# HGRN2 and pooling layer with a top-4 mixture-of-experts block

A Trainium2 kernel in raw Bass, and a series of changes to it. Each change is traced through the code, then its result is given.

The kernel runs one layer on 256 tokens: a front half with recurrent heads and pooling, then a 32-expert block that handles experts two at a time, 16 pairs in 8 bodies of two. The sync queue streams weights through a 16-slot `ring`. Its first 14 entries are the front weights and every pair then takes 24 chunks, so `landed[slot]` counts arrivals and `ring_read` counts entries that the tensor engine has finished with. For a pair the tensor engine computes gate, up and down products into PSUM banks 0-1, 2-3 and 4-5, gathers the next pair's tokens into banks 6-7, and combines the result through `gtT`. The vector and scalar engines clamp, gate, copy and add from those banks, and named semaphores order every hand-over. If an expert has more than 64 tokens, three more passes run under `If(over > 0)`.

## The inputs

The reference program's inputs, by name, type and shape:

~~~text
x: float32 [1, 256, 1024]
norm1_g: float32 [1, 1024]
w_in: float32 [1, 1024, 2560]
hgrn_lb: float32 [2, 512]
hgrn_norm_g: float32 [1, 128]
pool_w: float32 [1, 4, 128, 128]
pool_scale: float32 [1, 512]
w_out: float32 [1, 1024, 1024]
norm2_g: float32 [1, 1024]
router_w: float32 [1, 1024, 32]
router_b: float32 [1, 32]
w_gate: float32 [1, 32, 1024, 1024]
b_gate: float32 [1, 32, 1024]
w_up: float32 [1, 32, 1024, 1024]
b_up: float32 [1, 32, 1024]
w_down: float32 [1, 32, 1024, 1024]
b_down: float32 [1, 32, 1024]
norm_f_g: float32 [1024]
~~~

## The kernel

This version passes the check below. Parts that the changes do not touch are left out, as marked.

~~~python
from contextlib import ExitStack
import numpy as np
import concourse.bass as bass
from concourse import mybir
ALU = mybir.AluOpType
ACT = mybir.ActivationFunctionType
AX = mybir.AxisListType
F32 = mybir.dt.float32
I32 = mybir.dt.int32
U32 = mybir.dt.uint32
P = 128
D = 1024
SEQ = 256
T = SEQ // P
KC = D // P
HALF = 512
NH = D // HALF
HEADS = 4
CHUNK = 64
LEVELS = (128, 64, 32, 16, 8, 4, 2, 1)
SMALL = 32
WINDOWS = (2, 4, 8, 16)
E = 32
TOPK = 4
SLOTS = 64
PASSES = SEQ // SLOTS
PAIRS = E // 2
BODIES = PAIRS // 2
ROWS = 2
RING = 16
QUARTERS = KC // ROWS
CPP = 3 * QUARTERS * 2
FRONT = 14
AHEAD = 1
LIMIT = 7.0
ALPHA = 1.702
EPS = 1e-6
TAB = PASSES * E + 2
def layer_constants():
    t = np.arange(P)
    parts = {
# ... lines 42 to 44 left out
        "slot": np.tile(np.arange(SLOTS), (P, 1)),
        "expert": np.tile(np.arange(E), (P, 1)),
# ... lines 47 to 52 left out
    parts["short"] = np.tile(np.concatenate([n / np.minimum(np.arange(1, w + 1), n) for n in WINDOWS]), (P, 1))
# ... lines 54 to 58 left out
def hybrid_hgrn2_pool_moe(nc, A, out):
# ... lines 60 to 64 left out
    with ExitStack() as ctx:
        sems = {}
        def sem(name):
            if name not in sems:
                sems[name] = ctx.enter_context(nc.semaphore(name))
            return sems[name]
        def sb(name, shape, dt=F32):
            return ctx.enter_context(nc.sbuf_tensor(name, shape, dt))
        bank = [ctx.enter_context(nc.psum_tensor(f"bank{i}", [P, HALF], F32)) for i in range(8)]
# ... lines 74 to 80 left out
        def view(n):
            at[0] += n
            return work[:, at[0] - n:at[0]]
# ... lines 84 to 100 left out
        at[0] = 0
        xsT = [view(KC * P).rearrange("p (c s) -> p c s", c=KC) for _ in range(2)]
        bias = view(D)
        at[0] = 2048 + 4096
        gt, sg, up, yy, spare = (view(D) for _ in range(5))
        actT = view(D).rearrange("p (c s) -> p c s", c=KC)
        gtT = view(T * P)
        pick = view(T * P).rearrange("p (t s) -> p t s", t=T)
        pickg = view(T * P).rearrange("p (t s) -> p t s", t=T)
        parts = work[:, 5120:5120 + T * P].rearrange("p (t s) -> p t s", t=T)
        assert at[0] <= 13056
        which = which_rows[:]
        def small(name, n, dt=F32):
            return sb(name, [P, n], dt)
        g1, g2 = small("g1", KC), small("g2", KC)
        lbr = sb("lbr", [P, 2, HEADS])
        lb, oml = small("lb", HEADS), small("oml", HEADS)
        pool_w = sb("pool_w_sb", [P, HEADS, P])
        pool_s, hnorm = small("pool_s", HEADS), small("hnorm", 1)
# ... lines 120 to 139 left out
        def const(name):
            a, n = const_at[name]
            return consts[:, a:a + n]
        ident, before, ones, thrice = const("ident"), const("before"), const("ones"), const("thrice")
        slot_no, expert_no = const("slot"), const("expert")
        masks = const("masks").rearrange("p (l t) -> p l t", t=SMALL)
        short = const("short").rearrange("p (g t) -> p g t", g=len(WINDOWS))
        landed = [sem(f"landed{s}") for s in range(RING)]
        ring_read = sem("ring_read")
        def slot_of(i, j):
            return (FRONT + CPP * i + j) % RING
        def row_by_row(q):
            return q >= 2 * CPP - 2
        def landed_at(n, i, j):
            turns = (FRONT + CPP * i + j) // RING + (slot_of(i, j) >= FRONT)
            return 16 * turns + n * (16 * 2 * CPP // RING)
        BACK = FRONT - RING + 1
        aside = ((19, (gt, sg)), (21, (up, yy)), (26, (actT.rearrange("p c s -> p (c s)"),
                                                       xsT[1].rearrange("p c s -> p (c s)"))),
                 (33, (work[:, 3072:4096], work[:, 4096:5120])), (40, (work[:, 5120:6144], spare)))
        def chunk(pair, j):
            w = A[("w_gate", "w_up", "w_down")[j // (2 * QUARTERS)]]
            c = ROWS * (j % (2 * QUARTERS) // 2)
            return w[0, pair * 2 + j % 2].rearrange("(c p) n -> p c n", p=P)[:, c:c + ROWS, :]
        def load_aside(eng, k):
            j, rows = aside[k]
            for c in range(ROWS):
                eng.dma_start(rows[c], chunk(j // CPP, j % CPP)[:, c, :]).then_inc(sem(f"aside_in{k}"), 16)
        def from_aside(eng, k):
            j, rows = aside[k]
            eng.wait_ge(sem(f"aside_in{k}"), 16 * ROWS)
            eng.wait_ge(ring_read, AHEAD + j + BACK)
            for c in range(ROWS):
                ins = eng.tensor_copy(ring[:, slot_of(0, j), c], rows[c])
            ins.then_inc(landed[slot_of(0, j)], 16)
        def aside_used(eng, k):
            j = aside[k][0]
            eng.wait_ge(landed[slot_of(0, j)], landed_at(0, 0, j))
        def w_out_half(s):
            return ring[:, 2 * s:2 * s + 2].rearrange("p s c n -> p (s c) n")
        def front_block(s):
            return ring[:, 2 * s:2 * s + 2].rearrange("p s c n -> p (s c n)").rearrange("p (c n) -> p c n", c=KC)
        def overflowed(eng):
            eng.wait_ge(sem("flag_ready"), 1)
            return eng.value_load(flag[0:1, 0:1], min_val=0, max_val=1)
        def product_done(eng, name, b, s):
            if b == 0:
                eng.wait_ge(sem(name), 1)
            else:
                eng.wait_ge(ring_read, AHEAD + 2 * s + 2)
        def lvl(b, half):
            return b.rearrange("p (n two h) -> p n two h", two=2, h=half)
        block = ctx.enter_context(nc.Block())
        @block.sync
        def _(sp):
            for t in range(T):
                sp.dma_start(x[:, t, :], x_dram[:, t, :]).then_inc(sem(f"x_in{t}"), 16)
            for s, col in enumerate((1, 0, 2, 4, 3)):
                if s:
                    sp.dma_start(front_block(s), w_in[:, :, col * HALF:(col + 1) * HALF]).then_inc(sem(f"front_in{s}"), 16)
                    continue
                for h in range(2):
                    r = slice(h * HALF // 2, (h + 1) * HALF // 2)
                    sp.dma_start(front_block(s)[:, :, r],
                                 w_in[:, :, col * HALF:(col + 1) * HALF][:, :, r]).then_inc(sem(f"front_in0_{h}"), 16)
            for s, h in ((5, 1), (6, 0)):
                sp.dma_start(w_out_half(s), w_out[:, 4 * h:4 * h + 4, :]).then_inc(sem(f"front_in{s}"), 16)
            def fill(i, j, src):
                slot, q = slot_of(i, j), CPP * i + j
                if not row_by_row(q):
                    sp.dma_start(ring[:, slot], src).then_inc(landed[slot], 16)
                    return
                sp.dma_start(ring[:, slot, 0], src[:, 0, :]).then_inc(landed[slot], 16)
                last_rows.append((slot, src))
                if q == 2 * CPP - 1:
                    for e, (s, rows) in enumerate(last_rows[-2:]):
                        sp.dma_start(ring[:, s, 1], rows[:, 1, :]).then_inc(sem(f"last_row{e}"), 16)
            last_rows = []
            first = [j for j, _ in aside]
            for q in range(2 * CPP):
                if q not in first:
                    if q + BACK > 0:
                        sp.wait_ge(ring_read, AHEAD + q + BACK)
                    fill(q // CPP, q % CPP, chunk(q // CPP, q % CPP))
            def load(n, i, pair):
                p = n * 2 + i
                for j in range(CPP):
                    w = A[("w_gate", "w_up", "w_down")[j // (2 * QUARTERS)]]
                    c = ROWS * (j % (2 * QUARTERS) // 2)
                    e = sp.snap(pair * 2 + j % 2)
                    src = w[0, e].rearrange("(c p) n -> p c n", p=P)[:, c:c + ROWS, :]
                    sp.wait_ge(ring_read, AHEAD + p * CPP + j + BACK)
                    fill(i, j, src)
            with sp.Fori(1, BODIES) as n:
                for i in range(2):
                    load(n, i, n * 2 + i)
            over = overflowed(sp)
            with sp.If(over > 0):
                with sp.Fori(1, PASSES) as c:
                    with sp.Fori(0, BODIES) as n:
                        for i in range(2):
                            load(c * BODIES + n, i, n * 2 + i)
            for t in range(T):
                for nh in range(NH):
                    r = slice(nh * HALF, (nh + 1) * HALF)
                    sp.wait_ge(sem("out_ready"), T * t + nh + 1)
                    sp.dma_start(out_dram[:, t, r], x[:, t, r]).then_inc(sem("out_sent"), 16)
            sp.wait_ge(sem("out_sent"), 16 * T * NH)
        @block.gpsimd
        def _(pool):
# ... lines 250 to 256 left out
            def rsqrt(o, i, n, name):
                for t in range(T):
                    pool.wait_ge(sem(f"{name}_mean"), t + 1)
                    pool.tensor_tensor(o[:, n * t:n * (t + 1)], i[:, n * t:n * (t + 1)], expo[:, 0:n],
                                       ALU.pow).then_inc(sem(f"{name}_rstd"), 1)
# ... lines 262 to 268 left out
        def _(act):
            def dma(dst, src, name):
                act.dma_start(dst, src, allow_slow_non_contiguous=True).then_inc(sem(name), 16)
            act.wait_ge(sem("expo_set"), 1)
            act.activation(expo2[:], expo[:], ACT.Square).then_inc(sem("squared"), 1)
# ... lines 274 to 289 left out
            for b in range(2):
                product_done(act, "f_done", b, 0)
                act.activation(fs[:, b * HALF:(b + 1) * HALF], bank[4 + b][:], ACT.Sigmoid).then_inc(sem("f_sig"), 1)
            act.wait_ge(sem("k_ready"), 1)
            act.activation(fs, fs, ACT.Ln).then_inc(sem("logf_ready"), 1)
            for b in range(2):
                product_done(act, "q_done", b, 1)
                act.activation(lv[0][:, b * HALF:(b + 1) * HALF], bank[6 + b][:], ACT.Sigmoid).then_inc(sem("q_sig"), 1)
            def level_exp(n):
                act.wait_ge(sem("diff_ready"), n + 1)
                act.activation(lv[n % 4], lv[n % 4], ACT.Exp).then_inc(sem("decay_ready"), 1)
# ... lines 301 to 357 left out
            def pair_steps(n, i, pair):
                p = n * 2 + i
                act.wait_ge(sem("gt_ready"), p * 2 + 2)
                act.wait_ge(sem("gated"), AHEAD + p)
                act.activation(sg, gt, ACT.Sigmoid, scale=ALPHA).then_inc(sem("sg_ready"), 1)
                aside_used(act, 2)
                act.wait_ge(sem("combined"), AHEAD + p * 4)
                act.wait_ge(sem("gtT_done"), p + 1)
                act.copy(gtT, bank[0][:, 0:T * P]).then_inc(sem("gtT_ready"), 1)
                for h in range(2):
                    act.wait_ge(sem("actT_done"), p * 2 + h + 1)
                    act.copy(actT[:, 4 * h:4 * h + 4, :], bank[h][:].rearrange("p (c s) -> p c s", c=4)).then_inc(sem("actT_ready"), 1)
                act.wait_ge(sem("half_done"), p * 3 + 3)
                act.copy(yy[:, 0:HALF], bank[4][:]).then_inc(sem("y0_ready"), 1)
# ... lines 372 to 375 left out
            with act.If(over > 0):
                with act.Fori(1, PASSES) as c:
                    with act.Fori(0, BODIES) as n:
                        for i in range(2):
                            pair_steps(c * BODIES + n, i, n * 2 + i)
                act.wait_ge(sem("added"), AHEAD + PASSES * PAIRS * 4)
            for q in range(T * NH):
                act.wait_ge(sem("added"), AHEAD + PAIRS * 4 - T * NH + q + 1)
                t, r = q % T, slice(q // T * HALF, (q // T + 1) * HALF)
                act.activation((gt, sg)[t][:, r], x[:, t, r], ACT.Square,
                               accum_out=ssc[:, NH * t + q // T:NH * t + q // T + 1]).then_inc(sem("normf_sum"), 1)
        @block.tensor
        def _(pe):
            def mm(o, l, r, first, last):
                return pe.matmul(o, l, r, start=first, stop=last)
            def turn(rows, t, h, b0, name):
                for c in range(4):
                    ins = pe.transpose(bank[b0 + 2 * t + h][:, c * P:(c + 1) * P],
                                       rows[:, t, (4 * h + c) * P:(4 * h + c + 1) * P], ident)
                    if c == 2 and b0 == 0 and t == 0 and h == 0:
                        ins.then_inc(ring_read, AHEAD)
                ins.then_inc(sem(name), 1)
            def keep_clock(n, b, operand):
                for _ in range(n):
                    mm(bank[b][:, 0:P], operand, operand, True, True)
# ... lines 401 to 403 left out
            for h in range(2):
                for t in range(T):
                    pe.wait_ge(sem("hn_ready"), t + 1)
                    turn(hn, t, h, 0, "hT_done")
            def columns_first(s, b0, name, between=None):
                w = front_block(s)
                if s:
                    pe.wait_ge(sem(f"front_in{s}"), 16)
                for m in range(HEADS):
# ... lines 413 to 416 left out
                    for c in range(KC):
                        if s == 0 and m == 0 and c % 4 == 0:
                            pe.wait_ge(sem("hT_ready"), 2 + 2 * (c // 4))
                        if c == KC - 1 and m == HEADS - 1:
                            ins.then_inc(ring_read, 1)
                        ins = mm(bank[b0 + m // 2][:, m % 2 * SEQ:(m % 2 + 1) * SEQ], w[:, c, m * P:(m + 1) * P],
                                 hT[:, c, :], c == 0, c == KC - 1)
                    if m % 2:
                        ins.then_inc(ring_read if m == HEADS - 1 else sem(name), 1)
            def tokens_first(s, name):
                w = front_block(s)
                pe.wait_ge(sem(f"front_in{s}"), 16)
                for t in range(T):
                    for c in range(KC):
                        if c == KC - 1 and t == T - 1:
                            ins.then_inc(ring_read, 1)
                        ins = mm(bank[t][:], hT[:, c, t * P:(t + 1) * P], w[:, c, :], c == 0, c == KC - 1)
                    ins.then_inc(ring_read if t == T - 1 else sem(name), 1)
            def score(n):
                half = LEVELS[n] if n < len(LEVELS) else 0
# ... lines 437 to 483 left out
            pe.wait_ge(sem("diag_ready"), 4)
            for t in range(T):
                for h in range(HEADS):
                    o = bank[6 + t][:, h * P:(h + 1) * P]
                    v_h = [vv[:, u, h * P:(h + 1) * P] for u in range(T)]
                    ins = mm(o, scT[:, h * T + t, :], v_h[t], True, t == 0)
                    if t:
                        ins = mm(o, scX[:, h, :], v_h[0], False, True)
                ins.then_inc(sem("o_done"), 1)
            def w_out_rows(t, nh, s, between=None):
                rows, c0 = w_out_half(s), 4 if s == 5 else 0
                for c in range(4):
                    if t == T - 1 and nh == NH - 1 and c == 3:
                        ins.then_inc(ring_read, 1)
                    if c == 1 and between:
                        between()
                    ins = mm(bank[2 * t + nh][:], ocT[:, c0 + c, t * P:(t + 1) * P],
                             rows[:, c, nh * HALF:(nh + 1) * HALF], s == 5 and c == 0, s == 6 and c == 3)
                return ins
            pe.wait_ge(sem("front_in5"), 16)
            pe.wait_ge(sem("gg_ready"), 2)
            for nh in range(NH):
                pe.wait_ge(sem("pooled_ready"), 4)
                w_out_rows(0, nh, 5)
            for t in range(T):
# ... lines 509 to 514 left out
            for nh in range(NH):
                ins = w_out_rows(1, nh, 5)
            ins.then_inc(ring_read, 1)
            pe.wait_ge(sem("front_in6"), 16)
            pe.wait_ge(sem("heads_ready"), HEADS)
            for nh in range(NH):
                w_out_rows(0, nh, 6).then_inc(sem("proj_done"), 1)
            w_out_rows(1, 0, 6).then_inc(sem("proj_done"), 1)
            def bias_rows(i, m, b0, halves=range(NH)):
                for nh in halves:
                    mm(bank[b0 + nh][:], which[m * E:(m + 1) * E, i, :],
                       bias[m * E:(m + 1) * E, nh * HALF:(nh + 1) * HALF], True, False)
            def route(t):
                for c in range(KC):
                    if c % 4 == 0:
                        pe.wait_ge(sem("hT2_ready"), 2 * t + c // 4 + 1)
                    g = c % 4
                    ins = mm(bank[2 + t][g * E:(g + 1) * E, 0:P], router[:, c, :], hT[:, c, t * P:(t + 1) * P],
                             c < 4, c >= 4)
                ins.then_inc(sem("parts_done"), 1)
            def turn_logits(t):
                pe.wait_ge(sem("parts_ready"), t + 1)
                mm(bank[2 + t][:, P:P + E], parts[:, t, :], thrice, True, True).then_inc(sem("logits_done"), 1)
            def bias_rows(i, m, b0, halves=range(NH)):
                for nh in halves:
                    mm(bank[b0 + nh][:], which[m * E:(m + 1) * E, i, :],
                       bias[m * E:(m + 1) * E, nh * HALF:(nh + 1) * HALF], True, False)
            for q in range(3):
                pe.wait_ge(sem("mixed"), q + 1)
                turn(x, q // 2, q % 2, 4, "hT2_done")
            route(0)
            w_out_rows(1, 1, 6, lambda: turn_logits(0)).then_inc(ring_read, 1)
            pe.wait_ge(sem("which_ready"), 1)
            pe.wait_ge(sem("bias_in"), 48)
            bias_rows(0, 0, 0, (0,))
            pe.wait_ge(sem("mixed"), 4)
            turn(x, 1, 1, 4, "hT2_done")
            bias_rows(0, 0, 0, (1,))
            route(1)
            keep_clock(1, 6, ones)
            turn_logits(1)
            pe.wait_ge(sem("chosen_ready"), 1)
            mm(bank[4][:, 0:E], before, chosen[:, 0, :], True, True)
            mm(bank[4][:, E:2 * E], ones, chosen[:, 0, :], True, False)
            keep_clock(6, 6, ones)
            pe.wait_ge(sem("chosen_ready"), 2)
            mm(bank[4][:, E:2 * E], before, chosen[:, 1, :], False, True).then_inc(sem("pos_done"), 1)
            mm(bank[5][:, 0:E], ones, chosen[:, 0, :], True, False)
            mm(bank[5][:, 0:E], ones, chosen[:, 1, :], False, True).then_inc(sem("count_done"), 1)
            keep_clock(2, 6, ones)
            def gather():
                for c in range(KC):
                    for t in range(T):
                        ins = mm(bank[6 + c // 4][:, c % 4 * P:(c % 4 + 1) * P], hn[:, t, c * P:(c + 1) * P],
                                 pick[:, t, :], t == 0, t == T - 1)
                    if c % 4 == 3:
                        ins.then_inc(sem("gathered"), 1)
            pe.wait_ge(sem("pick_ready"), 1)
            pe.wait_ge(sem("rows_ready"), 2)
            gather()
            def product(n, i, m, b0, lhs, operand, mid=None):
                if m:
                    bias_rows(i, m, b0)
                for k in range(QUARTERS):
                    j = 2 * QUARTERS * m + 2 * k
                    for e in range(2):
                        pe.wait_ge(landed[slot_of(i, j + e)], landed_at(n, i, j + e))
                    if k % 2 == 0:
                        operand(k // 2)
                    if k == 2 and mid:
                        mid()
                    rows = range(ROWS * k, ROWS * (k + 1))
                    order = [(nh, c) for nh in range(NH) for c in rows]
                    if row_by_row(CPP * i + j):
                        order = [(nh, c) for c in rows for nh in range(NH)]
                    for nh, c in order:
                        if c % ROWS and nh == 0 and row_by_row(CPP * i + j):
                            for e in range(2):
                                pe.wait_ge(sem(f"last_row{e}"), n * 16 + 16)
                        for e in range(2):
                            r = slice(e * SLOTS, (e + 1) * SLOTS)
                            ins = mm(bank[b0 + nh][r, :], lhs[:, c, r],
                                     ring[:, slot_of(i, j + e), c % ROWS, nh * HALF:(nh + 1) * HALF],
                                     False, c == KC - 1)
                            if c % ROWS == ROWS - 1 and nh == NH - 1:
                                ins.then_inc(ring_read, 1)
                        if c == KC - 1 and nh == 0:
                            ins.then_inc(sem("half_done"), 1)
            def pair_steps(n, i, pair):
                p = n * 2 + i
                product(n, i, 0, 0, xsT[i], lambda h: pe.wait_ge(sem("xs_ready"), p * 2 + h + 1))
                def gates_turned():
                    pe.wait_ge(sem("gt_ready"), p * 2 + 2)
                    pe.wait_ge(sem("pickg_ready"), p + 1)
                    for t in range(T):
                        ins = pe.transpose(bank[0][:, t * P:(t + 1) * P], pickg[:, t, :], ident)
                    ins.then_inc(sem("gtT_done"), 1)
                pe.wait_ge(sem("up_read"), AHEAD + p * 2)
                product(n, i, 1, 2, xsT[i], lambda h: None, gates_turned)
                pe.wait_ge(sem("pick_ready"), p + 2)
                pe.wait_ge(sem("added"), AHEAD + p * 4)
                gather()
                pe.wait_ge(sem("gtT_ready"), p + 1)
                for h in range(2):
                    pe.wait_ge(sem("act_ready"), p * 2 + h + 1)
                    for c in range(4):
                        ins = pe.transpose(bank[h][:, c * P:(c + 1) * P],
                                           up[:, (4 * h + c) * P:(4 * h + c + 1) * P], ident)
                    ins.then_inc(sem("actT_done"), 1)
                product(n, i, 2, 4, actT, lambda h: pe.wait_ge(sem("actT_ready"), p * 2 + h + 1),
                        lambda: bias_rows(1 - i, 0, 0))
                pe.wait_ge(sem("xs_ready"), p * 2 + 4)
                for nh in range(NH):
                    pe.wait_ge(sem(f"y{nh}_ready"), p + 1)
                    for t in range(T):
                        mm(bank[6 - 2 * nh + t][:], gtT[:, t * P:(t + 1) * P], yy[:, nh * HALF:(nh + 1) * HALF],
                           True, True).then_inc(sem("combined"), 1)
            with pe.Fori(0, BODIES) as n:
                for i in range(2):
                    pair_steps(n, i, n * 2 + i)
# ... lines 635 to 641 left out
            for nh in range(NH):
                mm(bank[2 + nh][:], ones[3 * E:3 * E + 1, :], bias[3 * E:3 * E + 1, nh * HALF:(nh + 1) * HALF],
                   True, True).then_inc(sem("normf_wide"), 1)
        @block.vector
        def _(dve):
            steps = [0]
            def seq(ins):
                steps[0] += 1
                ins.then_inc(sem("dve_step"), 1)
                dve.wait_ge(sem("dve_step"), steps[0])
            def ahead(ins, name):
                ins.then_inc(sem(name), AHEAD)
                dve.wait_ge(sem(name), AHEAD)
            def mean(o, i, scale, name):
                dve.tensor_scalar(o, i, scale, EPS, ALU.mult, ALU.add).then_inc(sem(name), 1)
# ... lines 657 to 659 left out
            for t in range(T):
                dve.wait_ge(sem("norm1_rstd"), t + 1)
                dve.tensor_scalar(hn[:, t, :], x[:, t, :], rstd[:, t:t + 1], None, ALU.mult).then_inc(sem("hn_ready"), 1)
            def from_turned(t, h, b0, g, done, count, name):
                dve.wait_ge(sem(done), count)
                dve.tensor_tensor(hT[:, 4 * h:4 * h + 4, t * P:(t + 1) * P],
                                  bank[b0 + 2 * t + h][:].rearrange("p (c t) -> p c t", c=4),
                                  g[:, 4 * h:4 * h + 4].unsqueeze(2).broadcast_to([P, 4, P]),
                                  ALU.mult).then_inc(sem(name), 1)
# ... lines 669 to 693 left out
            def wide(a):
                return a.broadcast_to([P, HEADS, CHUNK])
# ... lines 696 to 716 left out
                def finish(n):
                    half = LEVELS[n]
                    dve.wait_ge(sem("decay_ready"), n + 1)
                    ml, kl, ql = lvl(lv[n % 4], half), lvl(ks, half), lvl(qs, half)
                    dve.tensor_tensor(ml[:, :, 0, :], ml[:, :, 0, :], kl[:, :, 0, :], ALU.mult)
                    dve.tensor_tensor(ml[:, :, 1, :], ml[:, :, 1, :], ql[:, :, 1, :], ALU.mult).then_inc(sem("level_ready"), 1)
# ... lines 723 to 763 left out
            def add_mixed(t, nh):
                r = slice(nh * HALF, (nh + 1) * HALF)
                if t and nh:
                    dve.wait_ge(ring_read, AHEAD + FRONT)
                else:
                    dve.wait_ge(sem("proj_done"), 2 * t + nh + 1)
                dve.tensor_tensor(x[:, t, r], bank[2 * t + nh][:], x[:, t, r], ALU.add).then_inc(sem("mixed"), 1)
            def mean_of_halves(o, i, t, name, sums):
                dve.wait_ge(sem(f"{name}_sum"), sums)
                seq(dve.tensor_tensor(i[:, 2 * t:2 * t + 1], i[:, 2 * t:2 * t + 1], i[:, 2 * t + 1:2 * t + 2], ALU.add))
                mean(o[:, t:t + 1], i[:, 2 * t:2 * t + 1], 1.0 / D, f"{name}_mean")
            def logit_parts(t):
                dve.wait_ge(sem("parts_done"), t + 1)
                dve.tensor_copy(parts[:, t, :], bank[2 + t][:, 0:P]).then_inc(sem("parts_ready"), 1)
            def choose_experts(t):
                dve.wait_ge(sem("logits_done"), t + 1)
                dve.wait_ge(sem("norm2_rstd"), t + 1)
                seq(dve.scalar_tensor_tensor(logits[:, t, :], bank[2 + t][:, P:P + E], rstdb[:, t:t + 1], rbias[:],
                                             ALU.mult, ALU.add))
                seq(dve.max(top[:, t, :], logits[:, t, :]))
                seq(dve.max_index(topi[:, t, :], top[:, t, :], logits[:, t, :]))
                h = hit[:, t * TOPK:(t + 1) * TOPK, :]
                seq(dve.tensor_tensor(h, expert_no.unsqueeze(1).broadcast_to([P, TOPK, E]),
                                      topi[:, t, 0:TOPK].unsqueeze(2).broadcast_to([P, TOPK, E]),
                                      ALU.is_equal))
                dve.tensor_reduce(chosen[:, t, :], h.rearrange("p k e -> p e k"), AX.X, ALU.add).then_inc(sem("chosen_ready"), 1)
                dve.tensor_scalar(ntop[:, t:t + 1], top[:, t, 0:1], -1.0, None, ALU.mult).then_inc(sem("top_ready"), 1)
            def place_tokens():
                dve.wait_ge(sem("pos_done"), 1)
                dve.wait_ge(sem("chosen_ready"), 2)
                seq(dve.scalar_tensor_tensor(posn[:], bank[4][:, 0:2 * E].rearrange("p (t e) -> p t e", t=T), 1.0,
                                             chosen[:], ALU.add, ALU.mult))
                seq(dve.tensor_scalar(table[:, 0:T, 0:E], posn[:], -1.0, None, ALU.add))
                pick_slots(0, table[:, 0, 0:2])
                pick_slots(1, table[:, 1, 0:2]).then_inc(sem("pick_ready"), 1)
            def pick_slots(t, pos):
                return dve.tensor_tensor(pick[:, t, :].rearrange("p (e s) -> p e s", e=2),
                                         slot_no.unsqueeze(1).broadcast_to([P, 2, SLOTS]),
                                         pos.unsqueeze(2).broadcast_to([P, 2, SLOTS]), ALU.is_equal)
            def pick_rows(i, first):
                return dve.tensor_copy(which[:, i, :].rearrange("q (e s) -> q e s", e=2),
                                       thrice[0:3 * E, bass.ds(first, 2)].unsqueeze(2).broadcast_to([3 * E, 2, SLOTS]))
            def pick_gates(pos, gates):
                for t in range(T):
                    for e in range(2):
                        b = dve.tensor_scalar(pickg[:, t, e * SLOTS:(e + 1) * SLOTS], slot_no, pos[:, t, e:e + 1],
                                              gates[:, t, e:e + 1], ALU.is_equal, ALU.mult)
                b.then_inc(sem("pickg_ready"), 1)
            dve.wait_ge(sem("rest_in"), 96)
            dve.wait_ge(sem("table_set"), 1)
            dve.wait_ge(sem("consts_in"), 16)
            pick_rows(0, 0).then_inc(sem("which_ready"), 1)
            for nh in range(NH):
                add_mixed(0, nh)
            mean_of_halves(msb, ssb, 0, "norm2", NH)
            add_mixed(1, 0)
            for h in range(2):
                from_turned(0, h, 4, g2, "hT2_done", h + 1, "hT2_ready")
            from_turned(1, 0, 4, g2, "hT2_done", 3, "hT2_ready")
            logit_parts(0)
            choose_experts(0)
            add_mixed(1, 1)
            from_turned(1, 1, 4, g2, "hT2_done", 4, "hT2_ready")
            mean_of_halves(msb, ssb, 1, "norm2", 2 * NH)
            logit_parts(1)
            choose_experts(1)
            place_tokens()
            dve.wait_ge(sem("prob_ready"), 2)
            seq(dve.reciprocal(rps[:], psum_[:]))
            ahead(dve.tensor_tensor(prob[:], prob[:], rps[:].unsqueeze(2).broadcast_to([P, T, TOPK]), ALU.mult), "gated")
            ahead(dve.tensor_tensor(hitg[:], hit[:],
                                    prob[:].rearrange("p t k -> p (t k)").unsqueeze(2).broadcast_to([P, T * TOPK, E]),
                                    ALU.mult), "combined")
            dve.tensor_reduce(table[:, T:2 * T, 0:E], hitg[:].rearrange("p (t k) e -> p t e k", t=T), AX.X,
                              ALU.add).then_inc(sem("gate_ready"), 1)
            def choose(p, i, pair):
                dve.tensor_copy(cur[:], table[:, :, bass.ds(p * 2 + 2, 2)]).then_inc(sem("cur_ready"), 1)
                dve.wait_ge(sem("cur_ready"), p + 1)
                pick_rows(1 - i, dve.snap((pair + 1) % PAIRS * 2))
                for t in range(T):
                    a = pick_slots(t, cur[:, t, :])
                a.then_inc(sem("pick_ready"), 1)
                pick_gates(cur[:, 0:T, :], cur[:, T:2 * T, :])
            def gathered_rows(buf, count):
                for h in range(2):
                    dve.wait_ge(sem("gathered"), count + h + 1)
                    dve.tensor_tensor(buf[:, 4 * h:4 * h + 4, :], bank[6 + h][:].rearrange("p (c s) -> p c s", c=4),
                                      g2[:, 4 * h:4 * h + 4].unsqueeze(2).broadcast_to([P, 4, P]),
                                      ALU.mult).then_inc(sem("xs_ready"), 1)
# ... lines 853 to 860 left out
            ahead(dve.tensor_reduce(most[:], bank[5][:, 0:E], AX.X, ALU.max), "up_read")
            dve.tensor_scalar(flag[:], most[:], float(SLOTS), None, ALU.is_gt).then_inc(sem("flag_ready"), 1)
            from_aside(dve, 0)
            def pair_steps(n, i, pair):
                p = n * 2 + i
                first = AHEAD + p * CPP + FRONT
                aside_used(dve, 0)
                for h in range(2):
                    if h:
                        dve.wait_ge(ring_read, first + CPP // 3)
                    else:
                        dve.wait_ge(sem("half_done"), p * 3 + 1)
                    dve.tensor_scalar(gt[:, h * HALF:(h + 1) * HALF], bank[h][:], LIMIT, None, ALU.min)\
                       .then_inc(sem("gt_ready"), 1)
                dve.wait_ge(sem("sg_ready"), p + 1)
                dve.tensor_tensor(gt, gt, sg, ALU.mult).then_inc(sem("gated"), 1)
                dve.wait_ge(sem("gtT_done"), p + 1)
                dve.wait_ge(sem("gathered"), p * 2 + 2)
                choose(p, i, pair)
                aside_used(dve, 1)
                for h in range(2):
                    if h:
                        dve.wait_ge(ring_read, first + 2 * CPP // 3)
                    else:
                        dve.wait_ge(sem("half_done"), p * 3 + 2)
                    dve.tensor_scalar(up[:, h * HALF:(h + 1) * HALF], bank[2 + h][:], LIMIT, -LIMIT, ALU.min,
                                      ALU.max).then_inc(sem("up_read"), 1)
                dve.wait_ge(sem("gated"), AHEAD + p + 1)
                for h in range(2):
                    dve.wait_ge(sem("up_read"), AHEAD + p * 2 + h + 1)
                    r = slice(h * HALF, (h + 1) * HALF)
                    dve.scalar_tensor_tensor(up[:, r], up[:, r], 1.0, gt[:, r], ALU.add, ALU.mult).then_inc(sem("act_ready"), 1)
                aside_used(dve, 2)
                gathered_rows(xsT[1 - i], p * 2 + 2)
                dve.wait_ge(ring_read, first + CPP)
                dve.wait_ge(sem("combined"), AHEAD + p * 4)
                dve.tensor_copy(yy[:, HALF:D], bank[5][:]).then_inc(sem("y1_ready"), 1)
                dve.wait_ge(sem("added"), AHEAD + p * 4)
                for nh in range(NH):
                    for t in range(T):
                        r = slice(nh * HALF, (nh + 1) * HALF)
                        dve.wait_ge(sem("combined"), AHEAD + p * 4 + T * nh + t + 1)
                        dve.tensor_tensor(x[:, t, r], bank[6 - 2 * nh + t][:], x[:, t, r], ALU.add).then_inc(sem("added"), 1)
            over = overflowed(dve)
            with dve.Fori(0, BODIES) as n:
                for i in range(2):
                    pair_steps(n, i, n * 2 + i)
            with dve.If(over > 0):
                with dve.Fori(1, PASSES) as c:
                    with dve.Fori(0, BODIES) as n:
                        for i in range(2):
                            pair_steps(c * BODIES + n, i, n * 2 + i)
                dve.wait_ge(sem("added"), AHEAD + PASSES * PAIRS * 4)
            dve.wait_ge(sem("added"), AHEAD + PAIRS * 4)
            for t in range(T):
                mean_of_halves(msc, ssc, t, "normf", T * (NH - 1) + t + 1)
# ... lines 917 to 923 left out
_INS = ["x", "norm1_g", "w_in", "hgrn_lb", "hgrn_norm_g", "pool_w", "pool_scale", "w_out", "norm2_g", "router_w",
        "router_b", "w_gate", "b_gate", "w_up", "b_up", "w_down", "b_down", "norm_f_g"]
def kernel(**inputs):
# ... lines 927 to 933 left out
    for name, a in arrays.items():
        args[name[3:]] = nc.dram_tensor(name, a.shape, mybir.dt.from_np(a.dtype), kind="ExternalInput").ap()
    out = nc.dram_tensor("out", (1, SEQ, D), F32, kind="ExternalOutput").ap()
# ... lines 937 to 940 left out
~~~

## The check

Each version is built for the chip and then run in the instruction-level simulator with its race detector on. The run must end, and the outputs must be finite and agree with the reference within bounds. A version can fail by a data race (a PSUM bank conflict among them), a semaphore race, a deadlock, NaN or inf, wrong values, a read of memory that it has not written, or a refusal by the build. The simulator fills memory that was never written with NaN and refuses most reads of bytes that still belong to an earlier tile.

## Change 1, to the kernel above

~~~diff
--- before.py
+++ after.py
@@ -148,8 +148,6 @@
         ring_read = sem("ring_read")
         def slot_of(i, j):
             return (FRONT + CPP * i + j) % RING
-        def row_by_row(q):
-            return q >= 2 * CPP - 2
         def landed_at(n, i, j):
             turns = (FRONT + CPP * i + j) // RING + (slot_of(i, j) >= FRONT)
             return 16 * turns + n * (16 * 2 * CPP // RING)
@@ -204,23 +202,12 @@
                                  w_in[:, :, col * HALF:(col + 1) * HALF][:, :, r]).then_inc(sem(f"front_in0_{h}"), 16)
             for s, h in ((5, 1), (6, 0)):
                 sp.dma_start(w_out_half(s), w_out[:, 4 * h:4 * h + 4, :]).then_inc(sem(f"front_in{s}"), 16)
-            def fill(i, j, src):
-                slot, q = slot_of(i, j), CPP * i + j
-                if not row_by_row(q):
-                    sp.dma_start(ring[:, slot], src).then_inc(landed[slot], 16)
-                    return
-                sp.dma_start(ring[:, slot, 0], src[:, 0, :]).then_inc(landed[slot], 16)
-                last_rows.append((slot, src))
-                if q == 2 * CPP - 1:
-                    for e, (s, rows) in enumerate(last_rows[-2:]):
-                        sp.dma_start(ring[:, s, 1], rows[:, 1, :]).then_inc(sem(f"last_row{e}"), 16)
-            last_rows = []
             first = [j for j, _ in aside]
-            for q in range(2 * CPP):
-                if q not in first:
-                    if q + BACK > 0:
-                        sp.wait_ge(ring_read, AHEAD + q + BACK)
-                    fill(q // CPP, q % CPP, chunk(q // CPP, q % CPP))
+            for j in range(2 * CPP):
+                if j not in first:
+                    if j + BACK > 0:
+                        sp.wait_ge(ring_read, AHEAD + j + BACK)
+                    sp.dma_start(ring[:, slot_of(0, j)], chunk(j // CPP, j % CPP)).then_inc(landed[slot_of(0, j)], 16)
             def load(n, i, pair):
                 p = n * 2 + i
                 for j in range(CPP):
@@ -229,7 +216,7 @@
                     e = sp.snap(pair * 2 + j % 2)
                     src = w[0, e].rearrange("(c p) n -> p c n", p=P)[:, c:c + ROWS, :]
                     sp.wait_ge(ring_read, AHEAD + p * CPP + j + BACK)
-                    fill(i, j, src)
+                    sp.dma_start(ring[:, slot_of(i, j)], src).then_inc(landed[slot_of(i, j)], 16)
             with sp.Fori(1, BODIES) as n:
                 for i in range(2):
                     load(n, i, n * 2 + i)
@@ -583,22 +570,16 @@
                         operand(k // 2)
                     if k == 2 and mid:
                         mid()
-                    rows = range(ROWS * k, ROWS * (k + 1))
-                    order = [(nh, c) for nh in range(NH) for c in rows]
-                    if row_by_row(CPP * i + j):
-                        order = [(nh, c) for c in rows for nh in range(NH)]
-                    for nh, c in order:
-                        if c % ROWS and nh == 0 and row_by_row(CPP * i + j):
+                    for nh in range(NH):
+                        for c in range(ROWS * k, ROWS * (k + 1)):
                             for e in range(2):
-                                pe.wait_ge(sem(f"last_row{e}"), n * 16 + 16)
-                        for e in range(2):
-                            r = slice(e * SLOTS, (e + 1) * SLOTS)
-                            ins = mm(bank[b0 + nh][r, :], lhs[:, c, r],
-                                     ring[:, slot_of(i, j + e), c % ROWS, nh * HALF:(nh + 1) * HALF],
-                                     False, c == KC - 1)
-                            if c % ROWS == ROWS - 1 and nh == NH - 1:
-                                ins.then_inc(ring_read, 1)
-                        if c == KC - 1 and nh == 0:
+                                r = slice(e * SLOTS, (e + 1) * SLOTS)
+                                ins = mm(bank[b0 + nh][r, :], lhs[:, c, r],
+                                         ring[:, slot_of(i, j + e), c % ROWS, nh * HALF:(nh + 1) * HALF],
+                                         False, c == KC - 1)
+                                if c % ROWS == ROWS - 1 and nh == NH - 1:
+                                    ins.then_inc(ring_read, 1)
+                        if k == QUARTERS - 1 and nh == 0:
                             ins.then_inc(sem("half_done"), 1)
             def pair_steps(n, i, pair):
                 p = n * 2 + i
~~~

The change drops the row-by-row loading of the last two chunks of each body, so every expert chunk that the sync queue loads comes in one DMA, and product runs all slots in one matmul order without the last_row semaphores. Two things are to be checked: whether landed_at still names the count at which both rows of a slot have arrived, and whether half_done and ring_read still fire only after the matmuls their waiters rely on.

A body has 48 chunks over 16 slots, so each slot is filled three times. Every fill now adds 16: one `dma_start` over both rows, or `from_aside` on its second copy. For chunk 46, slot 12, `turns` is 60 // 16 = 3, and `landed_at` gives 48 + 48n, exactly the fills up to that chunk. Chunk q is ring entry 14 + q and replaces entry q - 2; its load waits for `ring_read` at q, which is `AHEAD` plus q - 1 entries read. One load per slot is therefore open at a time, and the full count means that both rows are there.

In the new loops, k = 3 with nh = 0 ends at c = 7, e = 1, so `half_done` sits on the last matmul into `bank[b0]`. `ring_read` fires at odd c with nh = 1, once for each e, on the last of four reads of that slot. That is 8 per product and 24 per pair, as `first + CPP // 3` and the loader count. The TensorE page of the Trainium skill states that matmuls complete in program order, so each increment covers every earlier matmul.

Verdict: it passes the check.

Result: the version passed the check.

## Change 2, to the kernel above

~~~diff
--- before.py
+++ after.py
@@ -148,11 +148,11 @@
         ring_read = sem("ring_read")
         def slot_of(i, j):
             return (FRONT + CPP * i + j) % RING
-        def row_by_row(q):
-            return q >= 2 * CPP - 2
+        def loads(q):
+            return ROWS if q >= 2 * CPP - 2 else 1
         def landed_at(n, i, j):
-            turns = (FRONT + CPP * i + j) // RING + (slot_of(i, j) >= FRONT)
-            return 16 * turns + n * (16 * 2 * CPP // RING)
+            q, mine = CPP * i + j, [q for q in range(2 * CPP) if slot_of(0, q) == slot_of(i, j)]
+            return 16 * (1 + sum(loads(o) for o in mine if o < q)) + n * 16 * sum(loads(o) for o in mine)
         BACK = FRONT - RING + 1
         aside = ((19, (gt, sg)), (21, (up, yy)), (26, (actT.rearrange("p c s -> p (c s)"),
                                                        xsT[1].rearrange("p c s -> p (c s)"))),
@@ -206,14 +206,14 @@
                 sp.dma_start(w_out_half(s), w_out[:, 4 * h:4 * h + 4, :]).then_inc(sem(f"front_in{s}"), 16)
             def fill(i, j, src):
                 slot, q = slot_of(i, j), CPP * i + j
-                if not row_by_row(q):
+                if loads(q) == 1:
                     sp.dma_start(ring[:, slot], src).then_inc(landed[slot], 16)
                     return
                 sp.dma_start(ring[:, slot, 0], src[:, 0, :]).then_inc(landed[slot], 16)
                 last_rows.append((slot, src))
                 if q == 2 * CPP - 1:
-                    for e, (s, rows) in enumerate(last_rows[-2:]):
-                        sp.dma_start(ring[:, s, 1], rows[:, 1, :]).then_inc(sem(f"last_row{e}"), 16)
+                    for s, rows in last_rows[-2:]:
+                        sp.dma_start(ring[:, s, 1], rows[:, 1, :]).then_inc(landed[s], 16)
             last_rows = []
             first = [j for j, _ in aside]
             for q in range(2 * CPP):
@@ -585,12 +585,12 @@
                         mid()
                     rows = range(ROWS * k, ROWS * (k + 1))
                     order = [(nh, c) for nh in range(NH) for c in rows]
-                    if row_by_row(CPP * i + j):
+                    if loads(CPP * i + j) > 1:
                         order = [(nh, c) for c in rows for nh in range(NH)]
                     for nh, c in order:
-                        if c % ROWS and nh == 0 and row_by_row(CPP * i + j):
+                        if c % ROWS and nh == 0 and loads(CPP * i + j) > 1:
                             for e in range(2):
-                                pe.wait_ge(sem(f"last_row{e}"), n * 16 + 16)
+                                pe.wait_ge(landed[slot_of(i, j + e)], landed_at(n, i, j + e) + 16)
                         for e in range(2):
                             r = slice(e * SLOTS, (e + 1) * SLOTS)
                             ins = mm(bank[b0 + nh][r, :], lhs[:, c, r],
~~~

The change removes the last_row semaphores, counts the second-row DMAs of the last two chunks on landed as well, and recomputes landed_at from the loads per slot. Two things are to be checked: whether a landed count at landed_at can be reached only when row 0 has fully arrived, and whether landed_at matches the increments of every slot in every body.

Chunk 46 lies in slot 60 % 16 = 12, which also holds chunks 14 and 30. `landed_at(0, 1, 22)` is 16 * (1 + 2) = 48: 32 from those two, 16 from row 0. `fill` issues row 0 on `landed[12]`. The queue then waits for `ring_read` at 47, which concerns the reading of chunk 31, sends row 0 of chunk 47, and issues row 1 of slot 12 on `landed[12]` too. No line makes the sync queue wait for row 0 to arrive, so both transfers are open on one semaphore.

A DMA adds its 16 in single steps from up to 16 engines that finish independently. The DMA page of the Trainium skill warns that a later transfer sharing the semaphore can fill the earlier one's count. Eight engines done with both rows bring 32 to 48 while the other eight still owe row 0. The tensor engine's wait on `landed[slot_of(i, j + e)]` then passes, and c = 6 multiplies stale weights.

The totals agree: slots 12 and 13 gain 64 per body, the others 48, and `landed_at + 16` is 64. The sums are right, yet the wait for 48 can be met by either row.

Verdict: it fails with a semaphore race.

Result: the version failed with a semaphore race.

~~~text
SemaphoreRace: PE (I-2023) waits for semaphore $112 landed12 >= 48, which can be met by SP (I-143) (incremented it to 48) and also by SP (I-146) (incremented it to 64): on hardware the wait may pass after either.
~~~

## Change 3, to the kernel above

~~~diff
--- before.py
+++ after.py
@@ -572,17 +572,15 @@
             pe.wait_ge(sem("pick_ready"), 1)
             pe.wait_ge(sem("rows_ready"), 2)
             gather()
-            def product(n, i, m, b0, lhs, operand, mid=None):
-                if m:
-                    bias_rows(i, m, b0)
+            def product(n, i, m, b0, lhs, operand, between={}):
                 for k in range(QUARTERS):
                     j = 2 * QUARTERS * m + 2 * k
+                    if k in between:
+                        between[k]()
                     for e in range(2):
                         pe.wait_ge(landed[slot_of(i, j + e)], landed_at(n, i, j + e))
                     if k % 2 == 0:
                         operand(k // 2)
-                    if k == 2 and mid:
-                        mid()
                     rows = range(ROWS * k, ROWS * (k + 1))
                     order = [(nh, c) for nh in range(NH) for c in rows]
                     if row_by_row(CPP * i + j):
@@ -609,11 +607,14 @@
                     for t in range(T):
                         ins = pe.transpose(bank[0][:, t * P:(t + 1) * P], pickg[:, t, :], ident)
                     ins.then_inc(sem("gtT_done"), 1)
+                def next_rows():
+                    pe.wait_ge(sem("pick_ready"), p + 2)
+                    pe.wait_ge(sem("added"), AHEAD + p * 4)
+                    gather()
                 pe.wait_ge(sem("up_read"), AHEAD + p * 2)
-                product(n, i, 1, 2, xsT[i], lambda h: None, gates_turned)
-                pe.wait_ge(sem("pick_ready"), p + 2)
-                pe.wait_ge(sem("added"), AHEAD + p * 4)
-                gather()
+                bias_rows(i, 1, 2)
+                product(n, i, 1, 2, xsT[i], lambda h: None, {2: gates_turned, 3: next_rows})
+                bias_rows(i, 2, 4)
                 pe.wait_ge(sem("gtT_ready"), p + 1)
                 for h in range(2):
                     pe.wait_ge(sem("act_ready"), p * 2 + h + 1)
@@ -621,8 +622,10 @@
                         ins = pe.transpose(bank[h][:, c * P:(c + 1) * P],
                                            up[:, (4 * h + c) * P:(4 * h + c + 1) * P], ident)
                     ins.then_inc(sem("actT_done"), 1)
-                product(n, i, 2, 4, actT, lambda h: pe.wait_ge(sem("actT_ready"), p * 2 + h + 1),
-                        lambda: bias_rows(1 - i, 0, 0))
+                def next_gate_bias():
+                    pe.wait_ge(sem("actT_ready"), p * 2 + 2)
+                    bias_rows(1 - i, 0, 0)
+                product(n, i, 2, 4, actT, lambda h: pe.wait_ge(sem("actT_ready"), p * 2 + h + 1), {2: next_gate_bias})
                 pe.wait_ge(sem("xs_ready"), p * 2 + 4)
                 for nh in range(NH):
                     pe.wait_ge(sem(f"y{nh}_ready"), p + 1)
~~~

The change moves gather before the last quarter of the up product, issues the down bias before the actT transposes, and runs the between callbacks ahead of the landed waits. Two things are to be checked: whether the pick_ready and added waits in next_rows can be met with that quarter still unissued, and whether each bias_rows call writes its banks only after their last readers have finished.

`pick_ready` at p + 2 comes from `choose(p, i, pair)`. Before it the vector queue waits for `half_done` at 3p + 1 and `ring_read` at `first + 8`, both from the gate product, for `sg_ready`, for `gtT_done` from `gates_turned` at k = 2, and for `gathered` at 2p + 2, given by the gather one pair earlier or, for p = 0, before the loop. None of these needs quarter 3 of the up product, and neither does `aside_used(dve, 0)`, whose slot the vector queue's own `from_aside(dve, 0)` has filled. `added` at `AHEAD` + 4p counts the adds of pair p - 1, which precede `choose(p)` on the vector queue. Both waits in `next_rows` can be met.

`bias_rows(i, 1, 2)` still follows the `up_read` wait for banks 2 and 3. `bias_rows(i, 2, 4)` writes banks 4 and 5, last read by the adds of pair p - 1, which the `added` wait in `next_rows` has covered. For p = 0 the readers are `place_tokens` and the `most` reduction, covered by `pick_ready` and `up_read`. The transposes that follow touch banks 0 and 1 only, so the bias stays in place. `next_gate_bias` now precedes `operand(1)`, but carries its own `actT_ready` wait at 2p + 2, after both copies out of banks 0 and 1.

Verdict: it passes the check.

Result: the version passed the check.
